# A change to a kernel

A Trainium2 kernel in raw Bass for eight cores. Each change is traced through the code before it is run; then its result is given, and at the end why.

## The inputs

From the reference program:

~~~python
D_MODEL = 2048
BATCH = 8
SEQ = 2048
DEPTH = 1
HEAD_DIM = 128
N_ATTN_HEADS = 12
N_MLSTM_HEADS = 4
ATTN_WIDTH = N_ATTN_HEADS * HEAD_DIM
MLSTM_WIDTH = N_MLSTM_HEADS * HEAD_DIM
MIX_WIDTH = ATTN_WIDTH + MLSTM_WIDTH
WINDOWS = (128, 512, 2048)
DILATIONS = (1, 4, 16)
PAD_MULT = max(WINDOWS)
ROPE_THETA = 10000.0
MLSTM_CHUNK = 128
MLSTM_CONV = 4
D_FF = 5632
FFN_CONV = 3
EPS = 1e-6
IN_WIDTH = 3 * ATTN_WIDTH + 4 * MLSTM_WIDTH + 2 * N_MLSTM_HEADS
IN_SPLITS = (ATTN_WIDTH, 2 * ATTN_WIDTH, 3 * ATTN_WIDTH,
             3 * ATTN_WIDTH + MLSTM_WIDTH, 3 * ATTN_WIDTH + 2 * MLSTM_WIDTH,
             3 * ATTN_WIDTH + 3 * MLSTM_WIDTH, 3 * ATTN_WIDTH + 4 * MLSTM_WIDTH,
             3 * ATTN_WIDTH + 4 * MLSTM_WIDTH + N_MLSTM_HEADS)
kernel_name = 'hymba_mlstm_dilated_attn_convffn'
def setup_inputs(seed: int = 0) -> dict:
    key = jax.random.key(seed)
    ks = jax.random.split(key, 17)
    f32 = jnp.float32
    nrm = jax.random.normal
    x = nrm(ks[0], (BATCH, SEQ, D_MODEL), f32)
    norm_mix_g = 1.0 + 0.02 * nrm(ks[1], (DEPTH, D_MODEL), f32)
    w_in = nrm(ks[2], (DEPTH, D_MODEL, IN_WIDTH), f32) * D_MODEL ** -0.5
    q_norm_g = 1.0 + 0.02 * nrm(ks[3], (DEPTH, HEAD_DIM), f32)
    k_norm_g = 1.0 + 0.02 * nrm(ks[4], (DEPTH, HEAD_DIM), f32)
    mlstm_conv_w = nrm(ks[5], (DEPTH, MLSTM_CONV, 2 * MLSTM_WIDTH), f32) * MLSTM_CONV ** -0.5
    mlstm_conv_b = 0.02 * nrm(ks[6], (DEPTH, 2 * MLSTM_WIDTH), f32)
    b_igate = 0.1 * nrm(ks[7], (DEPTH, N_MLSTM_HEADS), f32)
    b_fgate = jnp.linspace(3.0, 6.0, N_MLSTM_HEADS, dtype=f32)[None, :] + 0.1 * nrm(ks[8], (DEPTH, N_MLSTM_HEADS), f32)
    mlstm_norm_g = 1.0 + 0.02 * nrm(ks[9], (DEPTH, MLSTM_WIDTH), f32)
    w_out = nrm(ks[10], (DEPTH, MIX_WIDTH, D_MODEL), f32) * MIX_WIDTH ** -0.5
    norm_ffn_g = 1.0 + 0.02 * nrm(ks[11], (DEPTH, D_MODEL), f32)
    w_up = nrm(ks[12], (DEPTH, D_MODEL, 2 * D_FF), f32) * D_MODEL ** -0.5
    ffn_conv_w = nrm(ks[13], (DEPTH, FFN_CONV, 2 * D_FF), f32) * FFN_CONV ** -0.5
    ffn_conv_b = 0.02 * nrm(ks[14], (DEPTH, 2 * D_FF), f32)
    w_down = nrm(ks[15], (DEPTH, D_FF, D_MODEL), f32) * D_FF ** -0.5
    return {'x': x, 'norm_mix_g': norm_mix_g, 'w_in': w_in, 'q_norm_g': q_norm_g, 'k_norm_g': k_norm_g,
            'mlstm_conv_w': mlstm_conv_w, 'mlstm_conv_b': mlstm_conv_b, 'b_igate': b_igate, 'b_fgate': b_fgate,
            'mlstm_norm_g': mlstm_norm_g, 'w_out': w_out, 'norm_ffn_g': norm_ffn_g, 'w_up': w_up,
            'ffn_conv_w': ffn_conv_w, 'ffn_conv_b': ffn_conv_b, 'w_down': w_down}
~~~

## The kernel

This version passes the check below. Parts that the changes do not touch are left out, as marked.

~~~python
import numpy as np
import concourse.bass as bass
import concourse.mybir as mybir
from concourse.bass_utils import run_bass_kernel_spmd
F32 = mybir.dt.float32
BF16 = mybir.dt.bfloat16
AF = mybir.ActivationFunctionType
ALU = mybir.AluOpType
S = 2048
D = 2048
P = 128
KC = 16
TT = 512
NT = 4
NHA = 12
NHM = 4
DFF = 5632
NFC = 44
# ... lines 19 to 26 stand in the diff
CF_QG = CF_G2 + 16
CF_KG = CF_QG + 1
CF_MCW = CF_KG + 1
CF_MCB = CF_MCW + 32
# ... lines 31 to 34 left out
NCF = CF_FCB + 88
TA = 256
NTA = S // TA
NST = 19
LAG = 7
NPT = 8
NCH = 16
HS = 1024
# ... lines 43 to 55 stand in the diff
    _T = _t // 2
    _w = [("v", _T, 2 * (_t % 2)), ("v", _T, 2 * (_t % 2) + 1)]
    if _t % 2:
        _w += [("og", _T, 0), ("og", _T, 1)]
    elif _T:
        _w += [("og", _T - 1, 2), ("og", _T - 1, 3)]
    SEQ1 += _w[:1] + ([("ss", _t + 1)] if _t < 7 else []) + ([("sq", _t + 2)] if _t < 6 else []) + _w[1:]
SEQ1 += [("og", 3, 2), ("og", 3, 3)]
GI = {ev: n for n, ev in enumerate([ev for ev in SEQ1 if ev[0] in ("v", "og")])}
NIT = NCH + 4
def fillers(it):
    k = it + 2
    return range(48 * k // NIT, 48 * (k + 1) // NIT)
# ... lines 69 to 74 stand in the diff
    w_qk = nc.dram_tensor("w_qk", [16 * P, KC * 256], F32, kind="ExternalInput").ap()
    w_v = nc.dram_tensor("w_v", [5 * P, KC * 512], F32, kind="ExternalInput").ap()
    w_g = nc.dram_tensor("w_g", [P, KC * 8], F32, kind="ExternalInput").ap()
    w_out = nc.dram_tensor("w_out", [D, D], F32, kind="ExternalInput").ap()
    w_up = nc.dram_tensor("w_up", [D, 2 * DFF], F32, kind="ExternalInput").ap()
    w_down = nc.dram_tensor("w_down", [DFF, D], F32, kind="ExternalInput").ap()
    cbd = nc.dram_tensor("cb", [P, NCB], F32, kind="ExternalInput").ap()
    cfd = nc.dram_tensor("cf", [P, NCF], F32, kind="ExternalInput").ap()
    csd = nc.dram_tensor("cs", [P, 2 * S], F32, kind="ExternalInput").ap()
    outT = nc.dram_tensor("outT", [D, S], F32, kind="ExternalOutput").ap()
    mixd = nc.dram_tensor("mixd", [D, S], BF16, kind="Internal").ap()
    x1d = nc.dram_tensor("x1d", [D, S], F32, kind="Internal").ap()
# ... lines 87 to 90 left out
    x_res = xsl.rearrange("(a p) (k t) -> p k a t", p=P, t=TA)
    mixd_v = mixd.rearrange("(kc p) t -> p kc t", p=P)
# ... lines 93 to 95 left out
    cb = nc.alloc_sbuf_tensor("cbs", [P, NCB], BF16)
    cf = nc.alloc_sbuf_tensor("cfs", [P, NCF], F32)
    wg = nc.alloc_sbuf_tensor("wg", [P, KC, 8], BF16)
    arena = nc.alloc_sbuf_tensor("arena", [P, ARENA_B // 2], BF16)
    def aview(boff, nelem, dt):
        nb = nelem * (4 if dt == F32 else 2)
        assert boff % 4 == 0 and boff + nb <= ARENA_B, (boff, nb)
        a = arena[:, boff // 2:(boff + nb) // 2]
        return a.bitcast(F32) if dt == F32 else a
    def b1view(boff, nelem, dt):
        nb = nelem * (4 if dt == F32 else 2)
        assert boff + nb <= 65536
        a = big1[:, boff // 2:(boff + nb) // 2]
        return a.bitcast(F32) if dt == F32 else a
    def bc_ap(base, dims):
        return bass.AP(base.tensor, base.offset, [list(base.ap[0])] + [list(d) for d in dims])
    ps = [nc.alloc_psum_tensor("ps%d" % i, [P, 512], F32) for i in range(8)]
    psb = [ps[i].bitcast(BF16) for i in range(8)]
    ident = cb[:, CB_ID:CB_ID + 128]
# ... lines 115 to 124 stand in the diff
    def w16(i):
        return wbuf[:, 8192 * i:8192 * (i + 1)]
    def cols512(i):
# ... lines 128 to 146 left out
    def r4(off, dt=F32):
# ... lines 148 to 173 left out
    sc_rs = [aview(16384 + i * 8192 + 2048, TT, F32) for i in range(2)]
    sc_t1 = [aview(16384 + i * 8192 + 4096, TT, F32) for i in range(2)]
    sc_t2 = [aview(16384 + i * 8192 + 6144, TT, F32) for i in range(2)]
    qTb = [aview(32768 + i * 4096, S, BF16) for i in range(2)]
    kTb = [aview(40960 + i * 4096, S, BF16) for i in range(2)]
    vbase = [49152, 65536]
    Vb = [[aview(vbase[i] + l * 4096, S, BF16).rearrange("p (b d) -> p b d", d=128) for l in range(3)]
          for i in range(2)]
    ptb = [aview(77824 + i * 1024, TT, BF16) for i in range(NPT)]
# ... lines 183 to 201 stand in the diff
    d_w = [sem("d_w%d" % i) for i in range(2)]
    d_xs = [sem("d_xs%d" % i) for i in range(3)]
    s_asq, s_ass, s_aln, s_ars, s_hT = sem("a_sq"), sem("a_ss"), sem("a_ln"), sem("a_rs"), sem("a_hT")
    s_g1, s_ge = sem("g1"), sem("ge")
    s_xz, s_xev, s_tap, s_cv1, s_hal, s_sl = sem("xz"), sem("xev"), sem("tap"), sem("cv1"), sem("hal"), sem("sl")
    s_gp, s_gt, s_e0, s_e1, s_lf, s_bp, s_ib, s_eb = (sem("gp"), sem("gt"), sem("e0"), sem("e1"), sem("lf"),
                                                      sem("bp"), sem("ib"), sem("eb"))
    s_f, s_fe = sem("f"), sem("fe")
    d_vst = [sem("d_vst%d" % i) for i in range(2)]
    s_dc = sem("dc")
    s_lr, s_p0, s_E, s_sc, s_kt = sem("lr"), sem("p0"), sem("E"), sem("sc"), sem("kt")
    s_dm1, s_dm2, s_st, s_qs, s_wk, s_kw = sem("dm1"), sem("dm2"), sem("st"), sem("qs"), sem("wk"), sem("kw")
    s_kv, s_R, s_cst, s_cbf, s_nS = sem("kv"), sem("R"), sem("cst"), sem("cbf"), sem("nS")
    s_mx, s_dl, s_dn, s_h1, s_hg, s_sqh = sem("mx"), sem("dl"), sem("dn"), sem("h1"), sem("hg"), sem("sqh")
    s_t4, s_l4, s_rsm, s_h2, s_hm = sem("t4"), sem("l4"), sem("rsm"), sem("h2"), sem("hm")
    d_hm = sem("d_hm")
# ... lines 218 to 229 stand in the diff
    d_xr2 = [sem("d_xr2%d" % i) for i in range(2)]
    d_ot = [sem("d_ot%d" % i) for i in range(2)]
    W_MV, W_OG, W_MQK = (2, 16), (0, 16), [(2, 32), (3, 16), (0, 32), (1, 16)]
    W_V = [(2, 48), (0, 48), (2, 64)]
    W_H = [(h % 4, [48, 16, 64, 16][h % 4] + 16 * (h // 4 + 1)) for h in range(NHA)]
# ... lines 235 to 238 left out
    w_need = []
# ... lines 240 to 243 left out
    def slot512(i):
        return cols512(i % 2)
    def slot256(i):
        return w16(i % 2)[:, 0:22 * 256].rearrange("p (k n) -> p k n", n=256)
    def bC(hf, jb):
        return NB_HALF * hf + jb
# ... lines 250 to 255 left out
    def v_item(b):
        return (b // NST,) + VSEQ[b % NST]
# ... lines 258 to 263 left out
    def v_before(h, name, T):
        if name == "b":
            return NST * (h - 2) + VSEQ.index(("b", 3)) + 1
        u = 15 * h + SSEQ.index((name, T)) - 4 - NPT
        if u < 0:
            return 0
# ... lines 270 to 283 stand in the diff
        e.dma_start(out=cb[:], in_=cbd).then_inc(d_cb, 16)
        load16(2, w_v, 0)
        load16(0, w_v, 1)
# ... lines 287 to 308 left out
        for i in range(NBLK):
            sl = d_w[i % 2]
# ... lines 311 to 332 left out
            else:
                jb2, kh = (k - 26) // 2, (k - 26) % 2
                e.dma_start(out=slot256(i),
                            in_=w_down_v[:, kh * 22:(kh + 1) * 22, jb2 * 256:(jb2 + 1) * 256]).then_inc(sl, 16)
    def sp_program(e):
        e.dma_start(out=cf[:], in_=cfd).then_inc(d_cf, 16)
        for tt in range(NTA):
# ... lines 340 to 342 left out
        def v_store(f):
            vb, i = f // 16, f % 16
            c0 = 512 * vb
# ... lines 346 to 362 left out
        def v_load(h):
            c0, V = h * 128, Vb[h % 2]
            if h >= 2:
                e.wait_ge(s_pv, NST * (h - 1))
            e.dma_start(out=V[0], in_=vd.rearrange("(i k) c -> k i c", k=128)[:, :, c0:c0 + 128]).then_inc(d_V[h % 2], 16)
            for T in range(4):
                e.dma_start(out=V[1][:, 4 * T:4 * (T + 1), :],
                            in_=vd[512 * T:512 * (T + 1), c0:c0 + 128].rearrange("(j i) c -> j i c", i=4)).then_inc(d_V[h % 2], 16)
            e.dma_start(out=V[2], in_=vd.rearrange("(j r) c -> j r c", r=16)[:, :, c0:c0 + 128]).then_inc(d_V[h % 2], 16)
# ... lines 372 to 375 left out
        v_load(0)
        v_load(1)
        def out_store(o):
# ... lines 379 to 441 stand in the diff
        for o in range(2):
            e.wait_ge(d_ot[o], 16 * 32)
    def pe_program(e):
        def sum_squares(tt):
            e.wait_ge(s_asq, tt + 1)
            if tt >= 2:
                e.wait_ge(s_aln, tt - 1)
            for kc in range(KC):
                mm = e.matmul(ps[2 + tt % 2][:, 0:TA], ones, sqA[:, kc, :], start=(kc == 0), stop=(kc == KC - 1))
            mm.then_inc(s_ass, 1)
# ... lines 452 to 455 left out
        def m_values(n, T, s):
# ... lines 457 to 461 left out
            sl = cols512(W_MV[0] // 2)
            for kc in range(KC):
                mm = e.matmul(bank[:], hT[:, kc, c * 128:(c + 1) * 128], sl[:, kc, :], start=(kc == 0), stop=(kc == KC - 1))
            mm.then_inc(s_g1, 1)
        def m_qk(n, p, T, i):
# ... lines 467 to 471 left out
            sl = cols256(W_MQK[h][0])
            for kc in range(KC):
                mm = e.matmul(bank[:], sl[:, kc, part * 128:(part + 1) * 128], hT[:, kc, T * TT:(T + 1) * TT],
                              start=(kc == 0), stop=(kc == KC - 1))
            mm.then_inc(s_g1, 1)
        def m_gates(n, T, h):
# ... lines 478 to 480 left out
            for kc in range(KC):
                mm = e.matmul(bank[:], cols512(W_OG[0] // 2)[:, kc, h * 128:(h + 1) * 128], hT[:, kc, T * TT:(T + 1) * TT],
# ... lines 483 to 493 left out
        for c in range(16):
            for kc in range(KC):
                mm = e.matmul(ps[7][:, c * 8:(c + 1) * 8], hT[:, kc, c * 128:(c + 1) * 128], wg[:, kc, :],
# ... lines 497 to 504 left out
        for c in range(16):
            mm = e.matmul(ps[6][:, c * 4:(c + 1) * 4], triu, lf[:, c, :], start=True, stop=True)
        mm.then_inc(s_bp, 1)
        def v_proj(f):
# ... lines 509 to 513 left out
            sl = cols512(W_V[vb][0] // 2)
            for kc in range(KC):
                mm = e.matmul(ps[f % 2][:], hT[:, kc, i * 128:(i + 1) * 128], sl[:, kc, :],
                              start=(kc == 0), stop=(kc == KC - 1))
            mm.then_inc(s_f, 1)
        def chunk_decay(c):
# ... lines 520 to 524 left out
            for h in range(4):
                mm = e.matmul(ps[2][:, h * 128:(h + 1) * 128], lfrep[:, h, :], triu, start=True, stop=True)
# ... lines 527 to 541 left out
        def chunk_state(c):
            st_, qs_, kw_ = st2[c % 2], qs2[c % 2], kw2[c % 2]
            if c < NCH - 1:
# ... lines 545 to 547 left out
                for h in range(4):
                    bk, o = ps[6 + h // 2], (h % 2) * 256
                    e.matmul(bk[:, o:o + 128], kw_[:, h, :], mvt[:, c, h * 128:(h + 1) * 128], start=True, stop=True)
                    mm = e.matmul(bk[:, o + 128:o + 256], kw_[:, h, :], ones, start=True, stop=True)
# ... lines 552 to 556 left out
            for h in range(4):
# ... lines 558 to 563 left out
                mm = e.matmul(ps[5][:, hs], ones, st_[:, hs], start=(c == 0), stop=True)
# ... lines 565 to 592 left out
        def proj_half(h, g, half):
            n, part, tt = 8 * h + g, g // 4, g % 4
# ... lines 595 to 601 left out
            sl = cols256(h % 4)
            for kc in range(8 * half, 8 * half + 8):
                mm = e.matmul(ps[n % 2][:], sl[:, kc, part * 128:(part + 1) * 128], hT[:, kc, tt * TT:(tt + 1) * TT],
# ... lines 605 to 616 left out
        def scores(a):
            h, name, T = s_item(a)
            q, k = qTb[h % 2], kTb[h % 2]
            if a % NST == 0:
                e.wait_ge(s_qk, 8 * (h + 1))
            if a >= 2:
                e.wait_ge(s_ex, a - 1)
            else:
                e.wait_ge(s_nS, NCH)
            bank = ps[4 + a % 2]
            for i in range(1 if col0(name, T) else 0, 4):
# ... lines 628 to 640 stand in the diff
            h, name, T = v_item(b)
            V1, V2, V3 = Vb[h % 2]
            num, den = ps[6], ps[7]
            if b % NST == 0:
                e.wait_ge(d_V[h % 2], 96 * (h // 2 + 1))
# ... lines 646 to 658 stand in the diff
                for i in range(i0, 4):
# ... lines 660 to 681 stand in the diff
                for k in half_slots(16 * h + 2 * g):
                    att_slot(k)
                proj_half(h, g, 1)
                if 8 * h + g > 0:
# ... lines 686 to 719 stand in the diff
                    e.wait_ge(d_w[bU(hf, ub) % 2], w_need[bU(hf, ub)])
                sl = slot512(bU(hf, ub))
                for gv in range(2):
# ... lines 723 to 741 stand in the diff
                        if kh == 0 and jb2 >= 2:
                            e.wait_ge(s_de, L - 7)
                        for k in range(22):
                            mm = e.matmul(bank[:], sl[:, k, jc2 * 128:(jc2 + 1) * 128],
                                          actT[:, kh * 22 + k, t2 * TT:(t2 + 1) * TT],
                                          start=(kh == 0 and k == 0), stop=(kh == 1 and k == 21))
                        if kh == 1:
                            mm.then_inc(s_d, 1)
                    if kh == 0:
                        mm.then_inc(s_dk, 1)
    def act_program(e):
        def square(tt):
            e.wait_ge(d_xs[tt % 3], 16 * (tt // 3 + 1))
# ... lines 755 to 774 left out
        def silu(m):
            p, T, i = m // 16, (m // 4) % 4, m % 4
            h = 2 * p + i // 2
            dst = mq if i % 2 == 0 else mk
# ... lines 779 to 871 left out
        def norm_out(m):
# ... lines 873 to 879 left out
            e.wait_ge(s_ln, m + 1)
            e.activation(out=sc_rs[m % 2], in_=sc_rs[m % 2], func=AF.Exp, scale=-0.5).then_inc(s_rs, 1)
        def scores_out(a):
# ... lines 883 to 886 left out
            if v_before(h, name, T) > 0:
                e.wait_ge(s_pv, v_before(h, name, T))
            if name == "b":
                e.activation(out=p3b[h % 2][:, 512 * T:512 * (T + 1)], in_=ps[4 + a % 2][:], func=AF.Exp).then_inc(s_ex, 1)
            else:
# ... lines 892 to 899 stand in the diff
            if o >= 2:
                e.wait_ge(s_ost, o - 1)
            e.activation(out=recb[o % 2], in_=ps[7][:], func=AF.Ln).then_inc(s_oln, 1)
            e.wait_ge(s_oln, o + 1)
            e.activation(out=recb[o % 2], in_=recb[o % 2], func=AF.Exp, scale=-1.0).then_inc(s_rec, 1)
# ... lines 905 to 912 stand in the diff
                for k in half_slots(16 * h + 2 * g):
                    att_slot(k)
                proj_out(n)
                if n > 0:
# ... lines 917 to 949 stand in the diff
                        if cp < 2:
                            e.wait_ge(s_g, GH + 32)
                        e.activation(out=y[:, 0:2], in_=halo[:, j, :], func=AF.Copy)
                    e.wait_ge(s_ev, u1)
                    if hf == 0:
# ... lines 955 to 965 stand in the diff
            e.wait_ge(d_xs[tt % 3], 16 * (tt // 3 + 1))
            for kc in range(KC):
                v = e.scalar_tensor_tensor(out=hT[:, kc, tt * TA:(tt + 1) * TA], in0=xs[tt % 3][:, kc, :],
                                           scalar=cf[:, CF_G1 + kc:CF_G1 + kc + 1], in1=rsA[tt % 2],
                                           op0=ALU.mult, op1=ALU.mult)
# ... lines 971 to 994 left out
        for tt in range(NTA):
# ... lines 996 to 1098 left out
        def rotate(m):
            i, h, tt = m % 2, m // 8, m % 4
            tsl = slice(tt * TT, (tt + 1) * TT)
            e.wait_ge(s_nm, m + 1)
            e.tensor_tensor(out=sc_t2[i], in0=ps[3][:], in1=sin2[:, tsl], op=ALU.mult).then_inc(s_t2, 1)
            e.tensor_tensor(out=sc_t1[i], in0=sc_qg[i], in1=cos2[:, tsl], op=ALU.mult).then_inc(s_t1, 1)
            e.wait_ge(s_t2, m + 1)
            e.wait_ge(s_t1, m + 1)
            e.tensor_tensor(out=sc_t1[i], in0=sc_t1[i], in1=sc_t2[i], op=ALU.add).then_inc(s_ta, 1)
            e.wait_ge(s_ta, m + 1)
# ... lines 1109 to 1142 stand in the diff
                for k in half_slots(16 * h + 2 * g):
                    att_slot(k)
                if n > 0:
                    rotate(n - 1)
# ... lines 1147 to 1170 stand in the diff
                    if hf == 0:
                        e.memset(y[:, 0:2], 0.0)
# ... lines 1173 to 1181 stand in the diff
                        if k == 0:
                            e.wait_ge(s_c1, ei + 1)
                        e.scalar_tensor_tensor(out=a, in0=y[:, k:k + HS], scalar=cf[:, CF_FCW + j * 3 + k:CF_FCW + j * 3 + k + 1],
# ... lines 1185 to 1191 stand in the diff
                    L = 32 * hf + 4 * jb2 + q4
                    e.wait_ge(s_d, L + 1)
# ... lines 1194 to 1200 stand in the diff
    pe_program(nc.tensor)
    act_program(nc.scalar)
    dve_program(nc.vector)
    return nc
def _consts():
    cbn = np.zeros((P, NCB), np.float32)
    i = np.arange(P)
    cbn[i, CB_ID + i] = 1.0
    cbn[:, CB_ONE:CB_ONE + 128] = 1.0
    for m in range(64):
# ... lines 1211 to 1224 stand in the diff
    cos = np.cos(ang).astype(np.float32)
    sin = np.sin(ang).astype(np.float32)
    cs = np.concatenate([np.concatenate([cos, cos], 0), np.concatenate([sin, sin], 0)], 1)
    return cbn, np.ascontiguousarray(cs)
def _params(inp):
    cfn = np.zeros((P, NCF), np.float32)
# ... lines 1231 to 1250 left out
def kernel(**inputs):
# ... lines 1252 to 1255 left out
    cbn, cs = _consts()
# ... lines 1257 to 1273 left out
~~~

## The check

Each version is built for the chip and then run in the instruction-level simulator with its race detector on. The run must end, and the outputs must be finite and agree with the reference within bounds. A version can fail by a data race, a semaphore race, a deadlock, NaN or inf, wrong values, a read of memory that it has not written, or a refusal by the build. The simulator fills memory that was never written with NaN and refuses most reads of bytes that still belong to an earlier tile.

## Change 1, to the kernel above

~~~diff
--- before.py
+++ after.py
@@ -19,8 +19,8 @@
 INW = 6664
 EPS = 1e-6
 LNSC = float(np.log(128.0 ** -0.5))
-CB_ID, CB_ONE, CB_PSG, CB_MOWN, CB_MPREV, CB_MOWN4, CB_MPREV4, CB_MOWN1 = 0, 128, 256, 384, 896, 1408, 1920, 2432
-NCB = 2944
+CB_ID, CB_ONE, CB_PSG, CB_MOWN, CB_MPREV = 0, 128, 256, 384, 896
+NCB = 1408
 CF_TRIU = 0
 CF_G1 = 128
 CF_G2 = CF_G1 + 16
@@ -43,13 +43,21 @@
 YW = 1026
 XPW = 516
 GH = 32 + 176
-ARENA_B = 106048
+ARENA_B = 109120
 SSEQ = [("b", b) for b in range(4)]
 VSEQ = []
 for _T in range(4):
     _n = ["o1", "p1", "o2"] + (["p2"] if _T else [])
     SSEQ += [(n, _T) for n in _n]
     VSEQ += [(n, _T) for n in ["b"] + _n]
+V_AT = []
+for _v, (_n, _T) in enumerate(VSEQ):
+    if _n == "b":
+        V_AT += [[]]
+    elif _n == "o1":
+        V_AT += [[_v - 1, _v]]
+    else:
+        V_AT += [[_v]]
 V_LAST = [v for v in range(NST) if v == NST - 1 or VSEQ[v + 1][1] != VSEQ[v][1]]
 SEQ1 = [("sq", 0), ("ss", 0), ("sq", 1)]
 for _t in range(8):
@@ -69,6 +77,9 @@
 def half_slots(hg):
     return range(max(0, NST * (hg - 18) // 16), max(0, NST * (hg - 17) // 16))
 SLOTS_IN_PROJ = NST * (16 * NHA - 18) // 16
+OUT_PART = {SLOTS_IN_PROJ + 8: 0, SLOTS_IN_PROJ + 10: 1}
+FIN = [SLOTS_IN_PROJ + d for d in (15, 16, 17, 19, 21, 22, 23, 24, 25, 26, 27, 28, 29)]
+HL = NHA - 1
 def build():
     nc = bass.Bass("TRN2", target_bir_lowering=False)
     xsl = nc.dram_tensor("xsl", [NTA * P, KC * TA], F32, kind="ExternalInput").ap()
@@ -115,10 +126,7 @@
     ones = cb[:, CB_ONE:CB_ONE + 128]
     psgn = cb[:, CB_PSG:CB_PSG + 128]
     mown = cb[:, CB_MOWN:CB_MOWN + 512]
-    mown1 = cb[:, CB_MOWN1:CB_MOWN1 + 512]
     mprev = cb[:, CB_MPREV:CB_MPREV + 512]
-    mown4 = cb[:, CB_MOWN4:CB_MOWN4 + 512]
-    mprev4 = cb[:, CB_MPREV4:CB_MPREV4 + 512]
     triu = cf[:, CF_TRIU:CF_TRIU + 128]
     def w8(i):
         return wbuf[:, 4096 * i:4096 * (i + 1)]
@@ -183,19 +191,27 @@
     p3b = [aview(86016 + i * 4096, S, BF16) for i in range(2)]
     recb = [aview(94208 + i * 2048, TT, F32) for i in range(2)]
     ostb = [aview(98304 + i * 1024, TT, BF16) for i in range(2)]
-    mixh = b1view(0, KC * HS, BF16).rearrange("p (k t) -> p k t", t=HS)
-    h2p = b1view(32768, KC * HS, BF16).rearrange("p (k t) -> p k t", t=HS)
+    numb = [aview(100352 + i * 2048, TT, F32) for i in range(2)]
+    regA, regB = 0, 32768
+    def tokens(off):
+        return b1view(off, KC * HS, BF16).rearrange("p (k t) -> p k t", t=HS)
+    mixh, h2p = [tokens(regA), tokens(regB)], [tokens(regB), tokens(regA)]
     actT = aview(0, NFC * HS, BF16).rearrange("p (c t) -> p c t", t=HS)
     rs2 = aview(90112, HS, F32)
     halo = aview(94208, 176, F32).rearrange("p (j w) -> p j w", w=2)
-    xr = [aview(i * 2048, TT, F32) for i in range(4)]
-    x1t = [aview(8192 + i * 2048, TT, F32) for i in range(2)]
-    sq2 = [aview(12288 + i * 1024, TT, BF16) for i in range(2)]
-    ybuf = [[b1view((si * 2 + gv) * YW * 4, YW, F32) for gv in range(2)] for si in range(2)]
-    ag = b1view(4 * YW * 4, HS, F32)
-    av = b1view(4 * YW * 4 + 4096, HS, F32)
-    xr2 = [b1view(4 * YW * 4 + 8192 + i * 2048, TT, F32) for i in range(2)]
-    otb = [ag[:, 0:TT], av[:, 0:TT]]
+    xr = [[aview(o + i * 2048, TT, F32) for i in range(3)] for o in (0, 95616)]
+    x1t = [[aview(o + 6144 + i * 2048, TT, F32) for i in range(3)] for o in (0, 95616)]
+    sq2 = [[aview(o + i * 1024, TT, BF16) for i in range(2)] for o in (12288, 90112)]
+    def by_half(off, n):
+        return [b1view(o + off, n, F32) for o in (regA, regB)]
+    ybuf = [[[b1view(o + (si * 2 + gv) * YW * 4, YW, F32) for gv in range(2)] for si in range(2)] for o in (regA, regB)]
+    ag, av = by_half(4 * YW * 4, HS), by_half(4 * YW * 4 + 4096, HS)
+    xr2 = [[b1view(o + 4 * YW * 4 + 8192 + i * 2048, TT, F32) for i in range(2)] for o in (regA, regB)]
+    otb = [[ag[hf][:, 0:TT], av[hf][:, 0:TT]] for hf in range(2)]
+    def out_item(i):
+        return 4 * (i // 8) + i % 4, (i // 4) % 2
+    def third(n, o):
+        return (n - o + 2) // 3
     sem = nc.alloc_semaphore
     d_cb, d_cf, d_wg, d_cs = sem("d_cb"), sem("d_cf"), sem("d_wg"), sem("d_cs")
     d_w8 = [sem("d_w8%d" % i) for i in range(4)]
@@ -218,12 +234,13 @@
     s_pj, s_pev, s_nm, s_ln, s_rs = sem("pj"), sem("pev"), sem("nm"), sem("ln"), sem("rs")
     s_t2, s_t1, s_ta, s_qk = sem("t2"), sem("t1"), sem("ta"), sem("qk")
     s_S, s_ex, s_mk, s_pv = sem("S"), sem("ex"), sem("mk"), sem("pv")
-    s_oln, s_rec, s_ost = sem("oln"), sem("rec"), sem("ost")
+    s_oln, s_rec, s_num, s_ost = sem("oln"), sem("rec"), sem("num"), sem("ost")
     d_ost = [sem("d_ost%d" % i) for i in range(2)]
     d_V = [sem("d_V%d" % i) for i in range(2)]
     d_mix = [sem("d_mix%d" % i) for i in range(2)]
-    d_xr = [sem("d_xr%d" % i) for i in range(4)]
-    d_x1 = [sem("d_x1%d" % i) for i in range(2)]
+    d_mixl = [sem("d_mixl%d" % i) for i in range(2)]
+    d_xr = [sem("d_xr%d" % i) for i in range(3)]
+    d_x1 = [sem("d_x1%d" % i) for i in range(3)]
     s_g, s_ev, s_sq, s_ss, s_rl, s_rs2 = sem("g"), sem("ev"), sem("sq"), sem("ss"), sem("rl"), sem("rs2")
     s_id, s_c1, s_cv, s_si, s_mu = sem("id"), sem("c1"), sem("cv"), sem("si"), sem("mu")
     s_dk, s_d, s_de = sem("dk"), sem("d"), sem("de")
@@ -270,14 +287,13 @@
         return NST * (u // 15) + VSEQ.index(SSEQ[u % 15 + 4]) + 1
     def col0(name, T):
         return 128 if name == "p1" and T == 0 else 0
+    def v_steps(k):
+        j = k - LAG
+        if j < 0 or j >= NST * NHA:
+            return []
+        return [(j // NST * NST + v, v in V_LAST) for v in V_AT[j % NST]]
     def by16(t):
-        return t[:].rearrange("p (r j) -> p r j", j=128)
-    def near(t, i):
-        return by16(t)[:, :, 8 * i:8 * (i + 1)]
-    def every4(t, r, T):
-        return by16(t)[:, r::4, 32 * T:32 * (T + 1)]
-    def tile_cols(t):
-        return t[:].rearrange("p (r j) -> p r j", j=32)
+        return t[:].rearrange("p (j r) -> p r j", r=16)
     def pool_program(e):
         def load16(slot, src, blk):
             e.dma_start(out=w8(slot) if src is w_qk else w16(slot // 2), in_=src[blk * P:(blk + 1) * P, :]).then_inc(d_w8[slot], 16)
@@ -379,63 +395,80 @@
             h, T = o // NT, o % NT
             e.wait_ge(s_ost, o + 1)
             e.dma_start(out=mixd[h * 128:(h + 1) * 128, T * TT:(T + 1) * TT], in_=ostb[o % 2]).then_inc(d_ost[o % 2], 16)
-        def mix_load(hf, k0, k1):
-            for t2 in range(2):
-                t0 = hf * HS + t2 * TT
-                e.dma_start(out=mixh[:, k0:k1, t2 * TT:(t2 + 1) * TT], in_=mixd_v[:, k0:k1, t0:t0 + TT]).then_inc(d_mix[t2], 16)
-        for o in range(44):
+        def mix_load(hf, t2, k0, k1, landed):
+            t0 = hf * HS + t2 * TT
+            e.dma_start(out=mixh[hf][:, k0:k1, t2 * TT:(t2 + 1) * TT], in_=mixd_v[:, k0:k1, t0:t0 + TT]).then_inc(landed[t2], 16)
+        def x_load(hf, i):
+            n, (jc, t2) = 32 * hf + i, out_item(i)
+            if i >= 3:
+                e.wait_ge(s_ev, GH * hf + i - 2)
+            a0 = 4 * hf + 2 * t2
+            e.dma_start(out=xr[hf][n % 3].rearrange("p (a t) -> p a t", t=TA), in_=x_res[:, jc, a0:a0 + 2, :]).then_inc(d_xr[n % 3], 16)
+        def x1_store(hf, i):
+            n, (jc, t2) = 32 * hf + i, out_item(i)
+            if i + 2 < 32:
+                x_load(hf, i + 2)
+            e.wait_ge(s_ev, GH * hf + i + 1)
+            t0 = hf * HS + t2 * TT
+            e.dma_start(out=x1d[jc * 128:(jc + 1) * 128, t0:t0 + TT], in_=x1t[hf][n % 3]).then_inc(d_x1[n % 3], 16)
+        for o in range(42):
             out_store(o)
             if o % NT == NT - 1 and o // NT + 2 < NHA:
                 v_load(o // NT + 2)
         e.wait_ge(s_pj, 8 * NHA)
         for o in range(2):
-            e.wait_ge(d_ost[o], 16 * 22)
-        mix_load(0, 12, 16)
-        mix_load(0, 0, 11)
-        for o in range(44, 48):
+            e.wait_ge(d_ost[o], 16 * 21)
+        for t2 in range(2):
+            mix_load(0, t2, 0, HL, d_mix)
+            mix_load(0, t2, 12, 16, d_mix)
+        e.wait_ge(s_qk, 8 * NHA)
+        x_load(0, 0)
+        x_load(0, 1)
+        for o in range(42, 45):
             out_store(o)
-        for o in range(2):
-            e.wait_ge(d_ost[o], 16 * 24)
-        mix_load(0, 11, 12)
+        e.wait_ge(d_ost[0], 16 * 23)
+        mix_load(0, 0, HL, HL + 1, d_mixl)
+        for i in range(3):
+            x1_store(0, i)
+        out_store(45)
+        e.wait_ge(d_ost[1], 16 * 23)
+        mix_load(0, 1, HL, HL + 1, d_mixl)
+        for i in range(3, 7):
+            x1_store(0, i)
+        out_store(46)
+        for i in range(7, 12):
+            x1_store(0, i)
+        out_store(47)
         for hf in range(2):
             hoff = hf * HS
             if hf == 1:
-                e.wait_ge(s_de, 32)
+                x_load(1, 0)
+                x_load(1, 1)
+            for i in range(0 if hf else 12, 32):
+                x1_store(hf, i)
+            for o in range(3):
+                e.wait_ge(d_x1[o], 16 * third(32 * (hf + 1), o))
+            e.wait_ge(s_g, GH * hf + 32)
+            if hf == 0:
+                e.wait_ge(s_g, GH)
                 for o in range(2):
-                    e.wait_ge(d_ot[o], 16 * 16)
-                mix_load(1, 0, 16)
-            def xload(i):
-                jc, t2 = i // 2, i % 2
-                if i >= 4:
-                    e.wait_ge(s_ev, GH * hf + i - 3)
-                e.dma_start(out=xr[i % 4].rearrange("p (a t) -> p a t", t=TA), in_=x_res[:, jc, 4 * hf + 2 * t2:4 * hf + 2 * t2 + 2, :]
-                            ).then_inc(d_xr[i % 4], 16)
-            xload(0)
-            xload(1)
-            for i in range(32):
-                jc, t2 = i // 2, i % 2
-                if i + 2 < 32:
-                    xload(i + 2)
-                e.wait_ge(s_ev, GH * hf + i + 1)
-                e.dma_start(out=x1d[jc * 128:(jc + 1) * 128, hoff + t2 * TT:hoff + (t2 + 1) * TT], in_=x1t[i % 2]
-                            ).then_inc(d_x1[i % 2], 16)
-            for o in range(2):
-                e.wait_ge(d_x1[o], 16 * 16 * (hf + 1))
-            e.wait_ge(s_g, GH * hf + 32)
+                    e.wait_ge(d_ost[o], 16 * 24)
+                for t2 in range(2):
+                    mix_load(1, t2, 0, 16, d_mix)
             for jb2 in range(8):
                 L0 = 32 * hf + 4 * jb2
                 def x1load(q4):
                     jc, t2 = jb2 * 2 + q4 // 2, q4 % 2
                     if L0 + q4 >= 2:
                         e.wait_ge(s_de, L0 + q4 - 1)
-                    e.dma_start(out=xr2[q4 % 2], in_=x1d[jc * 128:(jc + 1) * 128, hoff + t2 * TT:hoff + (t2 + 1) * TT]
+                    e.dma_start(out=xr2[hf][q4 % 2], in_=x1d[jc * 128:(jc + 1) * 128, hoff + t2 * TT:hoff + (t2 + 1) * TT]
                                 ).then_inc(d_xr2[q4 % 2], 16)
                 x1load(0)
                 x1load(1)
                 for q4 in range(4):
                     jc, t2 = jb2 * 2 + q4 // 2, q4 % 2
                     e.wait_ge(s_de, L0 + q4 + 1)
-                    e.dma_start(out=outT[jc * 128:(jc + 1) * 128, hoff + t2 * TT:hoff + (t2 + 1) * TT], in_=otb[q4 % 2]
+                    e.dma_start(out=outT[jc * 128:(jc + 1) * 128, hoff + t2 * TT:hoff + (t2 + 1) * TT], in_=otb[hf][q4 % 2]
                                 ).then_inc(d_ot[q4 % 2], 16)
                     if q4 + 2 < 4:
                         x1load(q4 + 2)
@@ -628,13 +661,13 @@
                 cols = slice(128 * i, 128 * (i + 1))
                 if name == "b":
                     r = 4 * T + i
-                    kk, qq = k[:, r::16], q[:, 128 * r:128 * (r + 1)]
+                    kk, qq = k[:, r::16], q[:, r::16]
                 elif name[1] == "1":
-                    j = 4 * T + i - (name == "p1")
-                    kk, qq = k[:, 128 * j:128 * (j + 1)], near(q, 4 * T + i)
+                    j, t = 4 * T + i - (name == "p1"), 4 * T + i
+                    kk, qq = k[:, 128 * j:128 * (j + 1)], q[:, 128 * t:128 * (t + 1)]
                 else:
                     j = T - (name == "p2")
-                    kk, qq = k[:, 512 * j + i:512 * (j + 1):4], every4(q, i, T)
+                    kk, qq = k[:, 512 * j + i:512 * (j + 1):4], q[:, 512 * T + i:512 * (T + 1):4]
                 mm = e.matmul(bank[:, cols], kk, qq, start=True, stop=True)
             mm.then_inc(s_S, 1)
         def values(b):
@@ -646,13 +679,14 @@
             e.wait_ge(s_mk, s_of(h, name, T))
             first = name == "b"
             if first and (h or T):
-                e.wait_ge(s_ost, NT * h + T)
+                e.wait_ge(s_num, NT * h + T)
+                e.wait_ge(s_oln, NT * h + T)
             if name == "b":
-                p3 = by16(p3b[h % 2])
+                p3 = p3b[h % 2][:].rearrange("p (r j) -> p r j", j=128)
                 for r in range(16):
-                    e.matmul(num[:, 32 * r:32 * (r + 1)], V3[:, r, :], p3[:, r, 32 * T:32 * (T + 1)], start=(r == 0), stop=False,
+                    e.matmul(num[:, r::16], V3[:, r, :], p3[:, r, 32 * T:32 * (T + 1)], start=(r == 0), stop=False,
                              skip_group_check=True)
-                mm = e.matmul(tile_cols(den), ones, p3[:, :, 32 * T:32 * (T + 1)], start=True, stop=False, skip_group_check=True)
+                mm = e.matmul(by16(den), ones, p3[:, :, 32 * T:32 * (T + 1)], start=True, stop=False, skip_group_check=True)
             else:
                 pt = ptb[pt_of(h, name, T)]
                 i0 = 1 if col0(name, T) else 0
@@ -660,22 +694,22 @@
                     p_i = pt[:, 128 * i:128 * (i + 1)]
                     if name[1] == "1":
                         v = V1[:, 4 * T + i - (name == "p1"), :]
-                        o = tile_cols(num)[:, :, 8 * i:8 * (i + 1)]
+                        o = num[:, 128 * i:128 * (i + 1)]
                     else:
                         v = V2[:, 4 * (T - (name == "p2")) + i, :]
-                        o = tile_cols(num)[:, i::4, :]
+                        o = num[:, i::4]
                     e.matmul(o, v, p_i, start=False, stop=False, skip_group_check=True)
                 if name[1] == "1":
-                    o = den[:].rearrange("p (r i j) -> p i r j", i=4, j=8)[:, i0:4, :, :]
+                    o = den[:, 128 * i0:512]
                 else:
-                    o = den[:].rearrange("p (a r j) -> p r a j", r=4, j=32)
+                    o = den[:].rearrange("p (m i) -> p i m", i=4)
                 mm = e.matmul(o, ones, pt[:, 128 * i0:512], start=False, stop=False, skip_group_check=True)
             mm.then_inc(s_pv, 1)
         def att_slot(k):
             if k < NST * NHA:
                 scores(k)
-            if LAG <= k < NST * NHA + LAG:
-                values(k - LAG)
+            for b, last in v_steps(k):
+                values(b)
         for h in range(NHA):
             for g in range(8):
                 proj_half(h, g, 0)
@@ -686,34 +720,54 @@
                     normsum(8 * h + g - 1)
                 for k in half_slots(16 * h + 2 * g + 1):
                     att_slot(k)
+        def out_group(hf, i, blocks):
+            u, (jc, t2) = GH * hf + i, out_item(i)
+            wb = bC(hf, i // 8)
+            if 0 in blocks:
+                if i % 8 == 0:
+                    e.wait_ge(d_w[wb % 2], w_need[wb])
+                if i % 8 == 0 or i == 4:
+                    e.wait_ge(d_mix[t2], [32, 48][hf])
+                if i >= 2:
+                    e.wait_ge(s_ev, u - 1)
+                elif hf == 0:
+                    e.wait_ge(s_pev, 8 * NHA)
+                else:
+                    e.wait_ge(s_de, 28)
+            if hf == 0 and HL in blocks and i % 4 == 0 and i < 8:
+                e.wait_ge(d_mixl[t2], 16)
+            for kc in blocks:
+                mm = e.matmul(ps[u % 2][:], slot512(wb)[:, kc, (jc % 4) * 128:(jc % 4 + 1) * 128],
+                              mixh[hf][:, kc, t2 * TT:(t2 + 1) * TT], start=(kc == 0), stop=(kc == HL), skip_group_check=True)
+            if HL in blocks:
+                mm.then_inc(s_g, 1)
+        OUT_K = [kc for kc in range(KC) if kc != HL]
+        def sumsq(hf, i):
+            t2 = out_item(i)[1]
+            e.wait_ge(s_sq, 32 * hf + i + 1)
+            if i % 4 == 0 and i < 8:
+                if hf == 0:
+                    e.wait_ge(s_ln, 8 * NHA)
+                    e.wait_ge(s_t2, 8 * NHA)
+                else:
+                    e.wait_ge(s_de, 28)
+            e.matmul(ps[2 + t2][:], ones, sq2[hf][i % 2], start=(i % 4 == 0 and i < 8), stop=(i % 4 == 3 and i >= 24),
+                     skip_group_check=True).then_inc(s_ss, 1)
         normsum(8 * NHA - 1)
         for k in range(SLOTS_IN_PROJ, NST * NHA + LAG):
             att_slot(k)
-        e.wait_ge(s_ost, NT * NHA)
-        e.wait_ge(s_t2, 8 * NHA)
+            if k in OUT_PART:
+                out_group(0, OUT_PART[k], OUT_K)
+            if k in FIN:
+                i = FIN.index(k)
+                out_group(0, i, [HL] if i < 2 else OUT_K + [HL])
+                if i >= 2:
+                    sumsq(0, i - 2)
         for hf in range(2):
-            def sumsq(i):
-                n = 32 * hf + i
-                e.wait_ge(s_sq, n + 1)
-                e.matmul(ps[6 + i % 2][:], ones, sq2[i % 2], start=(i < 2), stop=(i >= 30)).then_inc(s_ss, 1)
-            if hf == 1:
-                e.wait_ge(s_de, 32)
-            for i in range(32):
-                u, jb, jc4, t2 = GH * hf + i, i // 8, (i // 2) % 4, i % 2
-                if i % 8 == 0:
-                    e.wait_ge(d_w[bC(hf, jb) % 2], w_need[bC(hf, jb)])
-                if i < 2:
-                    e.wait_ge(d_mix[t2], [48, 64][hf])
-                if u >= 4:
-                    e.wait_ge(s_ev, u - 3)
-                sl = slot512(bC(hf, jb))
-                for kc in range(KC):
-                    mm = e.matmul(ps[u % 4][:], sl[:, kc, jc4 * 128:(jc4 + 1) * 128], mixh[:, kc, t2 * TT:(t2 + 1) * TT],
-                                  start=(kc == 0), stop=(kc == KC - 1))
-                mm.then_inc(s_g, 1)
-                if i > 0:
-                    sumsq(i - 1)
-            sumsq(31)
+            for i in range(0 if hf else len(FIN), 32):
+                out_group(hf, i, OUT_K + [HL])
+                if i >= 2:
+                    sumsq(hf, i - 2)
             for cp in range(NFC):
                 ub = cp // 2
                 if cp % 2 == 0:
@@ -723,19 +777,31 @@
                     c0 = gv * 256 + (cp % 2) * 128
                     for t2 in range(2):
                         u = GH * hf + 32 + 4 * cp + 2 * gv + t2
-                        e.wait_ge(s_ev, u - 3)
+                        if cp > 0:
+                            e.wait_ge(s_ev, u - 3)
+                        elif hf == 0:
+                            e.wait_ge(s_ex, NST * NHA)
+                            e.wait_ge(s_num, NT * NHA)
+                            e.wait_ge(s_oln, NT * NHA)
+                        else:
+                            e.wait_ge(s_de, 32)
                         for kc in range(KC):
-                            mm = e.matmul(ps[u % 4][:], sl[:, kc, c0:c0 + 128], h2p[:, kc, t2 * TT:(t2 + 1) * TT],
+                            mm = e.matmul(ps[4 + u % 4][:], sl[:, kc, c0:c0 + 128], h2p[hf][:, kc, t2 * TT:(t2 + 1) * TT],
                                           start=(kc == 0), stop=(kc == KC - 1))
                         mm.then_inc(s_g, 1)
-            e.wait_ge(s_ev, GH * (hf + 1))
+                        if cp == 0 and gv == 0 and t2 == 0:
+                            sumsq(hf, 30)
+                            sumsq(hf, 31)
             e.wait_ge(s_rs2, hf + 1)
-            e.wait_ge(s_mu, NFC * (hf + 1))
             for jb2 in range(8):
                 for kh in range(2):
                     i = bD(hf, jb2, kh)
                     e.wait_ge(d_w[i % 2], w_need[i])
                     sl = slot256(i)
+                    if jb2 == 0:
+                        e.wait_ge(s_mu, NFC * hf + 22 * (kh + 1))
+                    if jb2 == 1 and kh == 0:
+                        e.wait_ge(s_ev, GH * (hf + 1))
                     for q4 in range(4):
                         L, jc2, t2 = 32 * hf + 4 * jb2 + q4, q4 // 2, q4 % 2
                         bank = ps[4 * (jb2 % 2) + q4]
@@ -892,8 +958,6 @@
                 c0 = col0(name, T)
                 e.activation(out=ptb[pt_of(h, name, T)][:, c0:TT], in_=ps[4 + a % 2][:, c0:TT], func=AF.Exp).then_inc(s_ex, 1)
         def values_out(b):
-            if b % NST not in V_LAST:
-                return
             h, name, T = v_item(b)
             o = NT * h + T
             e.wait_ge(s_pv, b + 1)
@@ -905,8 +969,9 @@
         def att_slot(k):
             if k < NST * NHA:
                 scores_out(k)
-            if LAG <= k < NST * NHA + LAG:
-                values_out(k - LAG)
+            for b, last in v_steps(k):
+                if last:
+                    values_out(b)
         for h in range(NHA):
             for g in range(8):
                 n = 8 * h + g
@@ -917,33 +982,37 @@
                     norm_out(n - 1)
                 for k in half_slots(16 * h + 2 * g + 1):
                     att_slot(k)
+        def out_norm(hf, i):
+            n, (jc, t2) = 32 * hf + i, out_item(i)
+            e.wait_ge(s_ev, GH * hf + i + 1)
+            e.activation(out=h2p[hf][:, jc, t2 * TT:(t2 + 1) * TT], in_=x1t[hf][n % 3], func=AF.Copy,
+                         scale=cf[:, CF_G2 + jc:CF_G2 + jc + 1])
+            if n >= 2:
+                e.wait_ge(s_ss, n - 1)
+            e.activation(out=sq2[hf][i % 2], in_=x1t[hf][n % 3], func=AF.Square).then_inc(s_sq, 1)
         norm_out(8 * NHA - 1)
         for k in range(SLOTS_IN_PROJ, NST * NHA + LAG):
             att_slot(k)
+            if k - 2 in FIN:
+                out_norm(0, FIN.index(k - 2))
         for hf in range(2):
-            for i in range(32):
-                n, jc, t2 = 32 * hf + i, i // 2, i % 2
-                e.wait_ge(s_ev, GH * hf + i + 1)
-                e.activation(out=h2p[:, jc, t2 * TT:(t2 + 1) * TT], in_=x1t[i % 2], func=AF.Copy,
-                             scale=cf[:, CF_G2 + jc:CF_G2 + jc + 1])
-                if n >= 2:
-                    e.wait_ge(s_ss, n - 1)
-                e.activation(out=sq2[i % 2], in_=x1t[i % 2], func=AF.Square).then_inc(s_sq, 1)
+            if hf == 1:
+                for o in range(2):
+                    e.wait_ge(d_ot[o], 16 * 16)
+            for i in range(0 if hf else len(FIN) - 2, 32):
+                out_norm(hf, i)
             e.wait_ge(s_ss, 32 * (hf + 1))
             if hf == 1:
                 e.wait_ge(s_ev, GH)
             for t2 in range(2):
-                a = e.activation(out=rs2[:, t2 * TT:(t2 + 1) * TT], in_=ps[6 + t2][:], func=AF.Ln, scale=1.0 / D, bias=EPS)
+                a = e.activation(out=rs2[:, t2 * TT:(t2 + 1) * TT], in_=ps[2 + t2][:], func=AF.Ln, scale=1.0 / D, bias=EPS)
             a.then_inc(s_rl, 1)
             e.wait_ge(s_rl, hf + 1)
             e.activation(out=rs2, in_=rs2, func=AF.Exp, scale=-0.5).then_inc(s_rs2, 1)
-            if hf == 1:
-                for o in range(2):
-                    e.wait_ge(d_ot[o], 16 * 16)
             for cp in range(NFC):
                 q = NFC * hf + cp
                 for gv in range(2):
-                    ei, j, y = 2 * q + gv, cp + NFC * gv, ybuf[cp % 2][gv]
+                    ei, j, y = 2 * q + gv, cp + NFC * gv, ybuf[hf][cp % 2][gv]
                     u1 = GH * hf + 32 + 4 * cp + 2 * gv + 2
                     if hf == 1:
                         e.wait_ge(s_cv, ei - 3)
@@ -955,11 +1024,11 @@
                         e.activation(out=halo[:, j, :], in_=y[:, HS:HS + 2], func=AF.Copy)
                     if q >= 1:
                         e.wait_ge(s_mu, q)
-                    e.activation(out=ag if gv == 0 else av, in_=y[:, 2:2 + HS], func=AF.Identity,
+                    e.activation(out=ag[hf] if gv == 0 else av[hf], in_=y[:, 2:2 + HS], func=AF.Identity,
                                  scale=cf[:, CF_FCW + j * 3 + 2:CF_FCW + j * 3 + 3],
                                  bias=cf[:, CF_FCB + j:CF_FCB + j + 1]).then_inc(s_id, 1)
                 e.wait_ge(s_cv, 2 * q + 1)
-                e.activation(out=ag, in_=ag, func=AF.Silu).then_inc(s_si, 1)
+                e.activation(out=ag[hf], in_=ag[hf], func=AF.Silu).then_inc(s_si, 1)
     def dve_program(e):
         def norm_x(tt):
             e.wait_ge(s_ars, tt + 1)
@@ -1109,34 +1178,38 @@
             e.wait_ge(s_rs, m + 1)
             if h >= 2:
                 e.wait_ge(s_S, NST * (h - 1))
-            if m % 8 < 4:
-                dst = by16(qTb[h % 2])[:, :, 32 * tt:32 * (tt + 1)].rearrange("p r j -> p j r")
-                e.tensor_tensor(out=dst, in0=sc_t1[i].rearrange("p (j r) -> p j r", r=16),
-                                in1=sc_rs[i].rearrange("p (j r) -> p j r", r=16), op=ALU.mult).then_inc(s_qk, 1)
-            else:
-                e.tensor_tensor(out=kTb[h % 2][:, tsl], in0=sc_t1[i], in1=sc_rs[i], op=ALU.mult).then_inc(s_qk, 1)
+            e.tensor_tensor(out=(qTb if m % 8 < 4 else kTb)[h % 2][:, tsl], in0=sc_t1[i], in1=sc_rs[i], op=ALU.mult).then_inc(s_qk, 1)
         def mask(a):
             h, name, T = s_item(a)
             c0 = col0(name, T)
             t = p3b[h % 2][:, 512 * T:512 * (T + 1)] if name == "b" else ptb[pt_of(h, name, T)][:, c0:TT]
-            mk_ = {"b": mown, "o1": mown1, "p1": mprev, "o2": mown4, "p2": mprev4}[name]
+            mk_ = mprev if name[0] == "p" else mown
             e.wait_ge(s_ex, a + 1)
             e.tensor_tensor(out=t, in0=t, in1=mk_[:, c0:TT], op=ALU.mult).then_inc(s_mk, 1)
-        def values_out(b):
-            if b % NST not in V_LAST:
-                return
+        def num_out(b):
+            h, name, T = v_item(b)
+            o = NT * h + T
+            e.wait_ge(s_pv, b + 1)
+            if o >= 2:
+                e.wait_ge(s_ost, o - 1)
+            e.tensor_copy(out=numb[o % 2], in_=ps[6][:]).then_inc(s_num, 1)
+        def divide(b):
             h, name, T = v_item(b)
             o = NT * h + T
             e.wait_ge(s_rec, o + 1)
+            e.wait_ge(s_num, o + 1)
             if o >= 2:
                 e.wait_ge(d_ost[o % 2], 16 * (o // 2))
-            e.tensor_tensor(out=ostb[o % 2].rearrange("p (j r) -> p r j", r=16), in0=tile_cols(ps[6]),
-                            in1=tile_cols(recb[o % 2]), op=ALU.mult).then_inc(s_ost, 1)
+            e.tensor_tensor(out=ostb[o % 2], in0=numb[o % 2], in1=recb[o % 2], op=ALU.mult).then_inc(s_ost, 1)
         def att_slot(k):
             if k < NST * NHA:
                 mask(k)
-            if LAG <= k < NST * NHA + LAG:
-                values_out(k - LAG)
+            for b, last in v_steps(k - 1):
+                if last:
+                    divide(b)
+            for b, last in v_steps(k):
+                if last:
+                    num_out(b)
         for h in range(NHA):
             for g in range(8):
                 n = 8 * h + g
@@ -1147,24 +1220,28 @@
                 for k in half_slots(16 * h + 2 * g + 1):
                     att_slot(k)
         rotate(8 * NHA - 1)
-        for k in range(SLOTS_IN_PROJ, NST * NHA + LAG):
+        def out_add(hf, i):
+            n, u = 32 * hf + i, GH * hf + i
+            e.wait_ge(s_g, u + 1)
+            e.wait_ge(d_xr[n % 3], 16 * (n // 3 + 1))
+            if n >= 3:
+                e.wait_ge(s_sq, n - 2)
+                e.wait_ge(d_x1[n % 3], 16 * (n // 3))
+            e.tensor_tensor(out=x1t[hf][n % 3], in0=ps[u % 2][:], in1=xr[hf][n % 3], op=ALU.add).then_inc(s_ev, 1)
+        for k in range(SLOTS_IN_PROJ, NST * NHA + LAG + 1):
             att_slot(k)
+            if k - 1 in FIN:
+                out_add(0, FIN.index(k - 1))
         for hf in range(2):
-            for i in range(32):
-                n, u = 32 * hf + i, GH * hf + i
-                e.wait_ge(s_g, u + 1)
-                e.wait_ge(d_xr[i % 4], 16 * (8 * hf + i // 4 + 1))
-                if n >= 2:
-                    e.wait_ge(s_sq, n - 1)
-                    e.wait_ge(d_x1[i % 2], 16 * (n // 2))
-                e.tensor_tensor(out=x1t[i % 2], in0=ps[u % 4][:], in1=xr[i % 4], op=ALU.add).then_inc(s_ev, 1)
+            for i in range(0 if hf else len(FIN), 32):
+                out_add(hf, i)
             e.wait_ge(s_rs2, hf + 1)
-            for o in range(2):
-                e.wait_ge(d_x1[o], 16 * 16 * (hf + 1))
+            for o in range(3):
+                e.wait_ge(d_x1[o], 16 * third(32 * (hf + 1), o))
             for cp in range(NFC):
                 q = NFC * hf + cp
                 for gv in range(2):
-                    ei, j, y = 2 * q + gv, cp + NFC * gv, ybuf[cp % 2][gv]
+                    ei, j, y = 2 * q + gv, cp + NFC * gv, ybuf[hf][cp % 2][gv]
                     if ei >= 4:
                         e.wait_ge(s_id, ei - 3)
                         e.wait_ge(s_cv, ei - 3)
@@ -1173,9 +1250,9 @@
                     for t2 in range(2):
                         u = GH * hf + 32 + 4 * cp + 2 * gv + t2
                         e.wait_ge(s_g, u + 1)
-                        e.tensor_tensor(out=y[:, 2 + t2 * TT:2 + (t2 + 1) * TT], in0=ps[u % 4][:],
+                        e.tensor_tensor(out=y[:, 2 + t2 * TT:2 + (t2 + 1) * TT], in0=ps[4 + u % 4][:],
                                         in1=rs2[:, t2 * TT:(t2 + 1) * TT], op=ALU.mult).then_inc(s_ev, 1)
-                    a = ag if gv == 0 else av
+                    a = ag[hf] if gv == 0 else av[hf]
                     e.wait_ge(s_ev, GH * hf + 32 + 4 * cp + 2 * gv + 2)
                     e.wait_ge(s_id, ei + 1)
                     for k in (1, 0):
@@ -1185,7 +1262,7 @@
                                                in1=a, op0=ALU.mult, op1=ALU.add).then_inc(s_c1 if k else s_cv, 1)
                 e.wait_ge(s_cv, 2 * q + 2)
                 e.wait_ge(s_si, q + 1)
-                e.tensor_tensor(out=actT[:, cp, :], in0=ag, in1=av, op=ALU.mult).then_inc(s_mu, 1)
+                e.tensor_tensor(out=actT[:, cp, :], in0=ag[hf], in1=av[hf], op=ALU.mult).then_inc(s_mu, 1)
             e.wait_ge(s_mu, NFC * (hf + 1))
             for jb2 in range(8):
                 for q4 in range(4):
@@ -1194,7 +1271,7 @@
                     e.wait_ge(d_xr2[q4 % 2], 16 * (L // 2 + 1))
                     if L >= 2:
                         e.wait_ge(d_ot[q4 % 2], 16 * (L // 2))
-                    e.tensor_tensor(out=otb[q4 % 2], in0=ps[4 * (jb2 % 2) + q4][:], in1=xr2[q4 % 2],
+                    e.tensor_tensor(out=otb[hf][q4 % 2], in0=ps[4 * (jb2 % 2) + q4][:], in1=xr2[hf][q4 % 2],
                                     op=ALU.add).then_inc(s_de, 1)
     pool_program(nc.gpsimd)
     sp_program(nc.sync)
@@ -1211,14 +1288,9 @@
         cbn[m + 64, CB_PSG + m] = -1.0
         cbn[m, CB_PSG + m + 64] = 1.0
     own = (i[:, None] <= i[None, :]).astype(np.float32)
-    near = 16 * (i % 8) + i // 8
-    own1 = (i[:, None] <= near[None, :]).astype(np.float32)
-    prev1 = (i[:, None] >= near[None, :]).astype(np.float32)
-    far = 4 * (i % 32) + i // 32
-    own4 = (i[:, None] <= far[None, :]).astype(np.float32)
-    prev4 = (i[:, None] >= far[None, :]).astype(np.float32)
-    for c0, m in ((CB_MOWN, own), (CB_MOWN1, own1), (CB_MPREV, prev1), (CB_MOWN4, own4), (CB_MPREV4, prev4)):
-        cbn[:, c0:c0 + 512] = np.tile(m, (1, 4))
+    prev = (i[:, None] >= i[None, :]).astype(np.float32)
+    cbn[:, CB_MOWN:CB_MOWN + 512] = np.tile(own, (1, 4))
+    cbn[:, CB_MPREV:CB_MPREV + 512] = np.tile(prev, (1, 4))
     half = 64
     inv_freq = (10000.0 ** (-np.arange(half, dtype=np.float32) / half)).astype(np.float32)
     ang = np.arange(S, dtype=np.float32)[None, :] * inv_freq[:, None]
~~~

### Trace

1. Hunks in order.
 - Constants: masks cut to MOWN and MPREV, NCB 2944 to 1408.
 - ARENA_B +3072; new V_AT, with value item "b" moved into the "o1" slot.
 - New OUT_PART, FIN, HL.
 - Mask views removed.
 - Arena and big1 views: numb added; mixh, h2p, xr, x1t, sq2, ybuf, ag, av, xr2, otb per half; out_item, third.
 - Semaphores: s_num, d_mixl; d_xr and d_x1 now three each.
 - v_steps added; by16 rewritten; near, every4, tile_cols removed.
 - sp: mix_load, x_load, x1_store interleaved with out_store.
 - PE: scores and values use natural token order; out_group on banks 0/1, sumsq on 2/3, up-projection on 4 to 7.
 - ACT: out_norm inside the slot loop.
 - DVE: plain rotate store, one mask pair, num_out and divide, out_add inside the slot loop.
 - _consts: two mask tables.

2. Space. cb shrinks by 1536 bf16 columns, 3072 bytes; the arena grows 3072 bytes. The sum is unchanged. In the arena, numb covers 100352 to 104448, just above ostb. The second-half x buffers run from 95616 to 95616 + 12288 = 107904, inside 109120. halo ends at 94912, below 95616. aview's assert holds.

3. Value schedule. VSEQ has 4 + 5 + 5 + 5 = 19 entries. V_AT is [] at "b" and [v-1, v] at "o1", so items still run in index order and s_pv keeps its meaning. Does the delay of "b" starve a pt slot? Only "b" moves, and it reads p3b. The pt item of slot 23 (o1 of T0, next head) needs VSEQ 10 of the previous head, executed at slot 10 + 7 = 17. No starvation.

4. Release of ps[6] and ps[7]. values waits `e.wait_ge(s_num, NT * h + T)` and `e.wait_ge(s_oln, NT * h + T)`. s_num follows the tensor_copy out of ps[6]; s_oln follows the Ln out of ps[7]. For T=0 the last item, VSEQ 3, is at slot 10; DVE copies at slot 10 and divides at slot 11; the next "b" runs at slot 12. num_out waits s_ost >= o-1, so divide o-2 has read numb[o%2]. Both banks and numb are covered.

5. Denominator view. by16 now returns "p (j r) -> p j r", which walks columns contiguously. The moving operand `p3[:, :, 32 * T:32 * (T + 1)]` walks r outermost, then 32 values of j. Element 32r + j therefore lands in den column 32r + j, while the numerator puts the same token in column 16j + r through `num[:, r::16]`. Example: r=1, j=0 goes to den column 32 but num column 1. Does a size check stop it? Both sides hold 512 elements, and the passing code already fed a flat pt into a 4-D out, so dimension shapes need not match. The b part of the denominator is permuted over tokens: finite but wrong attention. This fault would show in the output comparison, if the run gets that far.

6. Early loads. `e.wait_ge(d_ost[o], 16 * 21)` covers outputs 0 to 41. mix_load(0, t2, 0, 11) reads heads 0 to 10, tokens 0 to 1023 only, so head 10 needs outputs 40 and 41. Covered. Head 11 comes through d_mixl after 23 even stores (output 44), then 23 odd stores (output 45). mixh[0] overwrites big1 after `e.wait_ge(s_pj, 8 * NHA)`. x_load comes after s_qk = 96.

7. Banks in the overlap. out_group 0 and 1 wait s_pev 96 before ps[0] and ps[1]; sumsq waits s_ln and s_t2 at 96 before ps[2] and ps[3]. Whether s_ln covers the last ACT read of ps[2] depends on left-out lines. Scores stay on 4/5, values on 6/7. The up-projection waits s_ex 228, s_num 48 and s_oln 48 before banks 4 to 7.

8. Slot numbers. SLOTS_IN_PROJ = 19 * 174 // 16 = 3306 // 16 = 206. FIN offsets 15, 16, 17, 19, 21, ..., 29 give 221, 222, 223, 225, 227, 228, 229, 230, 231, 232, 233, 234, 235: 13 entries. The PE loop is `range(SLOTS_IN_PROJ, NST * NHA + LAG)`, with 228 + 7 = 235 exclusive, so the last k is 234. LAG = 7 is printed and not in the diff. Does PE reach FIN[12] = 235? No.

9. What PE issues. In the loop: out_group 0 to 11 and sumsq 0 to 9. After it, `range(0 if hf else len(FIN), 32)` starts at 13. out_group 12 and sumsq 10 are issued nowhere. s_g is 12 after the loop.

10. DVE. `range(SLOTS_IN_PROJ, NST * NHA + LAG + 1)` ends at k = 235; `k - 1 in FIN` reaches 234, index 11. out_add 0 to 11 run, s_ev = 12. The next is out_add(0, 13), waiting s_g >= 14.

11. ACT. k ends at 234, so k - 2 ends at 232, index 9. out_norm 0 to 9 run, s_sq = 10. The later loop starts at len(FIN) - 2 = 11, skipping 10.

12. Do the first twelve items run? Output 44 divides at slot 209 + 3 + 7 + 1 = 220, before item 0 at 221. Output 45 divides at 225, before item 4 at 227, and SP stores it after x1_store 2, whose out_add is at DVE slot 224. out_add(3) needs x1 store 0, already issued. SP passes out_store(47) and stops at x1_store(0, 12), which needs s_ev >= 13.

13. The stop. PE issues out_group(0, 13): it needs s_ev >= 12, true; s_g becomes 13. Then sumsq(0, 11) waits s_sq >= 12. ACT runs out_norm(0, 11): s_ev >= 12 and s_ss >= 10 both hold; s_sq = 11. Then out_norm(0, 12) waits s_ev >= 13. DVE waits s_g >= 14 with s_g = 13. PE cannot reach out_group 14 because s_sq is 11. PE waits on ACT, ACT on DVE, DVE on PE, and SP on DVE. No other printed increment of s_g, s_ev or s_sq fits in between.

14. Could the scheduling differ? Each engine's order is fixed by Python loops with constant bounds, so the skipped item is absent on every schedule.

15. Rank. The misplaced denominator of step 5 is a value error seen only by comparison at the end. The skipped item 12 stops the run before any output row is stored. No earlier race was found on the printed lines. The forecast is a hang at the start of the remaining first-half output projection.

Verdict before the run: it deadlocks (chance of passing: 2 in 100).

### Result

The version deadlocked.

~~~text
DeadlockException: Deadlock detected!
simulate(): machine quiescent with 5 timeline(s) still parked — deadlock:
  Core 0: DVE waits for PE, PE waits for ACT, ACT waits for DVE.
  Core 0: DVE is stuck at I-26598 (EventSemaphore, just after kernel.py:1230): g (Sem198) is 13 and must be >= 14. PE I-9863 (Matmult, kernel.py:740) would add 1, but comes 18 instructions after I-9845, where PE is stuck; 401 more instructions would add to it.
  Core 0: PE is stuck at I-9845 (EventSemaphore, just before kernel.py:754): sq (Sem200) is 11 and must be >= 12. ACT I-22418 (Activation, kernel.py:992) would add 1, but comes 3 instructions after I-22415, where ACT is stuck; 51 more instructions would add to it.
  Core 0: ACT is stuck at I-22415 (EventSemaphore, just before kernel.py:988): ev (Sem199) is 12 and must be >= 13. DVE I-26602 (TensorTensor, kernel.py:1230) would add 1, but comes 4 instructions after I-26598, where DVE is stuck; 402 more instructions would add to it.
  Core 0: SP is stuck at I-683 (EventSemaphore, just before kernel.py:413): ev (Sem199) is 12 and must be >= 13. DVE I-26602 (TensorTensor, kernel.py:1230) would add 1, but comes 4 instructions after I-26598, where DVE is stuck; 402 more instructions would add to it.
  Core 0: PL is stuck at I-87 (EventSemaphore, just before kernel.py:342): g (Sem198) is 13 and must be >= 16. PE I-9863 (Matmult, kernel.py:740) would add 1, but comes 18 instructions after I-9845, where PE is stuck; 401 more instructions would add to it.
~~~

## Trying a fix

Steps 8 to 13 found this: "g" 13 against 14, "sq" 11 against 12 and "ev" 12 against 13 follow from FIN offset 29, which no loop reaches. Dropping it keeps all three hand-overs aligned and LAG unchanged. Step 5's denominator order is settled where `den` is written.

~~~diff
--- before.py
+++ after.py
@@ -79,5 +79,5 @@
 SLOTS_IN_PROJ = NST * (16 * NHA - 18) // 16
 OUT_PART = {SLOTS_IN_PROJ + 8: 0, SLOTS_IN_PROJ + 10: 1}
-FIN = [SLOTS_IN_PROJ + d for d in (15, 16, 17, 19, 21, 22, 23, 24, 25, 26, 27, 28, 29)]
+FIN = [SLOTS_IN_PROJ + d for d in (15, 16, 17, 19, 21, 22, 23, 24, 25, 26, 27, 28)]
 HL = NHA - 1
 def build():
@@ -687,5 +687,5 @@
                     e.matmul(num[:, r::16], V3[:, r, :], p3[:, r, 32 * T:32 * (T + 1)], start=(r == 0), stop=False,
                              skip_group_check=True)
-                mm = e.matmul(by16(den), ones, p3[:, :, 32 * T:32 * (T + 1)], start=True, stop=False, skip_group_check=True)
+                mm = e.matmul(den[:].rearrange("p (j r) -> p r j", r=16), ones, p3[:, :, 32 * T:32 * (T + 1)], start=True, stop=False, skip_group_check=True)
             else:
                 pt = ptb[pt_of(h, name, T)]
~~~

FIN now has 12 entries ending at 234: PE and DVE finish items 0 to 11 in their loops, ACT items 0 to 9, and the later loops resume at 12, 12 and 10. The denominator is written at 16j + r, as the numerator is. No space changes. The risk is a race or wrong value in the half changeover, hidden so far; the printed waits there appear to cover each reuse, though some lines are left out. Chance of passing: 87 in 100.

The patched version passed the check.

The run confirms the shorter `FIN`, which cures the fault; the patched version was not run on a chip. "offset 29, which no loop reaches" is loose: DVE's `k` does reach 235, but its test is `k - 1 in FIN`. The second hunk mends nothing: `by16` already returned `"p (j r) -> p r j"`, so "Step 5's denominator order is settled" names a fault that was not there.

## Why change 1 failed

The rule is the code's: every item that an engine's later loop counts as done, by `len(FIN)` or `len(FIN) - 2`, must have its slot, shifted by that engine's lag, inside that engine's slot range. Before the change one `for i in range(32):` per half issued every item on each engine. The Trainium skill's page on debugging hangs lists unsatisfiable semaphore waits as a cause, so a chip would hang too (not run).

The trace in hindsight. The forecast of a deadlock was right. Steps 8 and 9 decided it: the last PE slot is 234 and the thirteenth `FIN` entry is 235. Steps 10 to 13 recount correctly.

Step 5 is false from its first sentence: it reads the new `by16` as "p (j r) -> p j r", but the code has `return t[:].rearrange("p (j r) -> p r j", r=16)`. That view walks r outermost, so element 32r + j lands in den column 16j + r, the column that `num[:, r::16]` gives: r=1, j=0 goes to column 1 in both. The value error that step 15 repeats does not exist; the patched version writes the same view out at the matmul.

Step 7 left the last ACT read of `ps[2]` to unprinted lines. The passing run reported no race there.

To carry over. When work items are moved into a slot loop by a list of slot numbers and a later loop resumes at an index taken from the list's length, check on every engine, with its own lag, that each item counted as done has its slot inside that loop's range. An item counted as done whose shifted slot lies outside that range is issued by neither loop, and the other engines may wait for it.
